# A change to a kernel

A Trainium2 kernel in Tile for eight cores. Each change is traced through the code before it is run; then its result is given, and at the end why.

## The inputs

From the reference program:

~~~python
D_MODEL = 1024
BATCH = 1
SEQ = 256
DEPTH = 2
CHUNK = 64
Q_BLOCK = 128
A_HEADS = 8
A_HEAD_DIM = 64
A_WIDTH = A_HEADS * A_HEAD_DIM
B_WIDTH = 512
CONV_WIDTH = 3
C_HEADS = 4
C_KEY_DIM = 64
C_VAL_DIM = 128
C_KEY_WIDTH = C_HEADS * C_KEY_DIM
C_VAL_WIDTH = C_HEADS * C_VAL_DIM
C_LOWRANK = 16
C_GATE_TEMP = 16.0
N_BRANCHES = 3
D_FF = 2816
N_EXPERTS = 8
TOP_K = 2
N_DENSE = (DEPTH + 1) // 2
N_MOE = DEPTH // 2
EPS = 1e-6
IN_SIZES = (A_WIDTH, A_WIDTH, A_WIDTH, A_HEADS,
            B_WIDTH, B_WIDTH, B_WIDTH,
            C_KEY_WIDTH, C_KEY_WIDTH, C_VAL_WIDTH, C_LOWRANK, C_VAL_WIDTH)
IN_COLS = sum(IN_SIZES)
kernel_name = "hybrid_fox_conv_gla_moe_block"
_drawn_inputs = setup_float32
def setup_float32(seed: int = 0) -> dict:
    key = jax.random.key(0)
    ks = jax.random.split(key, 24)
    def nrm(k, shape, scale):
        return scale * jax.random.normal(k, shape, jnp.float32)
    D = D_MODEL
    return {
        "x": nrm(ks[0], (BATCH, SEQ, D), 1.0),
        "g_mix": 1.0 + nrm(ks[1], (DEPTH, D), 0.02),
        "w_in": nrm(ks[2], (DEPTH, D, IN_COLS), D ** -0.5),
        "b_f": 4.0 + nrm(ks[3], (DEPTH, A_HEADS), 0.1),
        "conv_w": nrm(ks[4], (DEPTH, CONV_WIDTH, B_WIDTH), CONV_WIDTH ** -0.5),
        "w_a2": nrm(ks[5], (DEPTH, C_LOWRANK, C_KEY_WIDTH), C_LOWRANK ** -0.5),
        "b_a": nrm(ks[6], (DEPTH, C_KEY_WIDTH), 0.1),
        "g_gla": 1.0 + nrm(ks[7], (DEPTH, C_VAL_WIDTH), 0.02),
        "w_pa": nrm(ks[8], (DEPTH, A_WIDTH, D), A_WIDTH ** -0.5),
        "w_pb": nrm(ks[9], (DEPTH, B_WIDTH, D), B_WIDTH ** -0.5),
        "w_pc": nrm(ks[10], (DEPTH, C_VAL_WIDTH, D), C_VAL_WIDTH ** -0.5),
        "w_gate": nrm(ks[11], (DEPTH, D, N_BRANCHES * D), D ** -0.5),
        "b_gate": nrm(ks[12], (DEPTH, N_BRANCHES * D), 0.1),
        "w_o": nrm(ks[13], (DEPTH, D, D), D ** -0.5),
        "g_ffn": 1.0 + nrm(ks[14], (DEPTH, D), 0.02),
        "ffn_w1": nrm(ks[15], (N_DENSE, D, D_FF), D ** -0.5),
        "ffn_w3": nrm(ks[16], (N_DENSE, D, D_FF), D ** -0.5),
        "ffn_w2": nrm(ks[17], (N_DENSE, D_FF, D), D_FF ** -0.5),
        "w_router": nrm(ks[18], (N_MOE, D, N_EXPERTS), D ** -0.5),
        "moe_w1": nrm(ks[19], (N_MOE, N_EXPERTS, D, D_FF), D ** -0.5),
        "moe_w3": nrm(ks[20], (N_MOE, N_EXPERTS, D, D_FF), D ** -0.5),
        "moe_w2": nrm(ks[21], (N_MOE, N_EXPERTS, D_FF, D), D_FF ** -0.5),
        "g_final": 1.0 + nrm(ks[22], (D,), 0.02),
    }
def setup_float32(seed=0):
    import zlib
    import numpy as np
    out = dict(_drawn_inputs(seed))
    spreads = {}
    factors = {'g_gla': 2.827, 'g_final': 2.825}
    for name, (base, spread) in spreads.items():
        noise = np.random.default_rng([zlib.crc32(name.encode()), seed]).standard_normal(out[name].shape)
        drawn = base * np.exp(spread * noise) if base else spread * noise
        out[name] = __import__('jax').numpy.asarray(drawn.astype(out[name].dtype))
    for name, factor in factors.items():
        out[name] = (out[name] * factor).astype(out[name].dtype)
    return out
def setup_inputs():
    return {k: jnp.asarray(v).astype(jnp.bfloat16) for k, v in setup_float32(0).items()}
~~~

## The kernel

This version passes the check below. Parts that the changes do not touch are left out, as marked.

~~~python
from contextlib import nullcontext
import concourse.bass as bass
from concourse import mybir
BF = mybir.dt.bfloat16
F16 = mybir.dt.float16
F32 = mybir.dt.float32
I32 = mybir.dt.int32
U16 = mybir.dt.uint16
NOSYNC = mybir.DependencyInfo(mybir.DependencyClass.NoSync, mybir.DependencyReason.DATA)
U32 = mybir.dt.uint32
ACT = mybir.ActivationFunctionType
ALU = mybir.AluOpType
AX = mybir.AxisListType
CORES = ("core_a", "core_b", "hbm")
GROUP = [list(range(8))]
SYNC = mybir.DependencyInfo(mybir.DependencyClass.Sync, mybir.DependencyReason.DATA)
WINDOW = 2400
EPS = 1e-6
NEG = -1.0e30
def input_shard_spec():
    return {
        "w_pa": (None, None, CORES),
# ... lines 23 to 32 left out
def kernel(tc, ins, outs):
    nc = tc.nc
    out = outs[0]
    pid = nc.partition_id()
    half = pid % 2
    ctxs = []
    def pool(name, **kw):
        p = tc.tile_pool(name=name, bufs=1, **kw)
        ctxs.append(p)
        return p.__enter__()
# ... lines 43 to 47 left out
    junk = p_jk.__enter__().tile([128, 512], F32, name="junk")
    p_ps = tc.psum_pool(name="psum", bufs=7)
    psum = [p_ps.__enter__()]
    def ps(dt=F32):
        return psum[0].tile([128, 512 if dt == F32 else 1024], dt, tag="ps", name="ps")
    order = tc.manual_schedule(engines={mybir.EngineType.PE, mybir.EngineType.SP})
    order.__enter__()
    LNEXP = "natural_log_exp_and_others"
    preload = nc.scalar.preload_act_table_set(LNEXP)
    last_preload = [preload]
    def lnexp_after(prev):
        with tc.issue_after(prev.ins):
            last_preload[0] = nc.scalar.preload_act_table_set(LNEXP)
    def act_ln(*a, **k):
        i = nc.scalar.activation(*a, **k)
        tc.add_manual_dep(i.ins, last_preload[0].ins.name, NOSYNC, reason="table")
        return i
    ident = cst.tile([128, 128], F16, name="ident")
    ident32 = cst.tile([128, 128], F32, name="ident32")
    identb = cst.tile([128, 128], BF, name="identb")
    ones32 = cst.tile([128, 128], F32, name="ones32")
    onesb = cst.tile([128, 128], BF, name="onesb")
    ones16 = cst.tile([128, 128], F16, name="ones16")
# ... lines 71 to 78 left out
    def load(dst, src, ns):
        i = nc.sync.dma_start(out=dst, in_=src)
        if not paced[0]:
            return
        t = 0
        for j in range(len(flight) - 1, -1, -1):
            t += flight[j][1]
            if t > WINDOW:
                tc.add_manual_dep(i.ins, flight[j][0], SYNC, reason="pace")
                break
        flight.append((i.ins.name, ns))
    x_in = act.tile([128, 2, 1024], BF, tag="E", name="x_in")
# ... lines 91 to 93 left out
    def load_a(l, eng, p):
        w = ins["w_in"][l].rearrange("(k p) c -> p k c", p=128)
        waf = wts.tile([128, 8, 17], BF, name=f"waf{l}")
        wa2 = wts.tile([16, 64], BF, name=f"wa2{l}")
        eng.dma_start(out=waf[:, :, 0:16], in_=w[:, :, 4104:4120])
        eng.dma_start(out=wa2[:], in_=ins["w_a2"][l][:, bass.ds((p // 2) * 64, 64)])
        eng.dma_start(out=waf[:, :, 16:17], in_=w[:, :, bass.ds(p + 1536, 1)])
        return waf, wa2
    pa = nc.scalar.partition_id()
    A0 = load_a(0, nc.scalar, pa)
    prm = cst.tile([64, 128], BF, name="prm")
# ... lines 105 to 112 left out
    zb = cst.tile([128, 2, 65], BF, name="zb")
# ... lines 114 to 116 left out
    negm = cst.tile([128, 128], BF, name="negm")
    utri = cst.tile([128, 128], F32, name="utri")
    bmask = cst.tile([128, 128], F32, name="bmask")
# ... lines 120 to 123 left out
    nutri = cst.tile([128, 256], F16, name="nutri")
    nc.gpsimd.tensor_scalar_mul(nutri[:, 0:128], utri[:], -1.0)
    nc.vector.memset(nutri[:, 128:256], -1.0)
    ustr = cst.tile([128, 128], F16, name="ustr")
# ... lines 128 to 130 left out
    UR = cst.tile([128, 256], F16, name="UR")
# ... lines 132 to 135 left out
    epst = cst.tile([128, 1], F32, name="epst")
    nc.vector.memset(epst[:], EPS)
    iota8 = cst.tile([128, 2, 8], F32, name="iota8")
    nc.gpsimd.iota(iota8[:], pattern=[[0, 2], [1, 8]], base=0, channel_multiplier=0, allow_small_or_imprecise_dtypes=True)
    iotas = cst.tile([128, 256], F16, name="iotas")
    nc.gpsimd.iota(iotas[:], pattern=[[1, 256]], base=0, channel_multiplier=0, allow_small_or_imprecise_dtypes=True)
    q16 = cst.tile([128, 256], F16, name="q16")
    k16 = cst.tile([128, 256], F16, name="k16")
    qt16 = cst.tile([128, 256], F16, name="qt16")
    S16 = cst.tile([128, 4, 128], F16, name="S16")
    zp = cst.tile([64, 258], F16, name="zp")
    for t in (q16, k16, qt16):
        nc.vector.memset(t[64:128, :], 0.0)
    zro = cst.tile([128, 128], F16, name="zro")
# ... lines 150 to 152 left out
    gfb = cst.tile([128, 128], BF, name="gfb")
# ... lines 154 to 156 left out
    def load_mixer(l):
        W = {}
        w = ins["w_in"][l].rearrange("(k p) c -> p k c", p=128)
        wi = wts.tile([128, 8, 768], BF, tag=f"wi{l}", name="wi")
# ... lines 161 to 171 left out
    def load_merge(l, W):
        wm = wts.tile([128, 5632], BF, tag=f"wm{l}", name="wm")
# ... lines 174 to 193 left out
    ffw = wts.tile([128, 8, 2, 352], BF, tag="ffw", name="ffw")
# ... lines 195 to 198 left out
    fw2 = wts.tile([128, 3, 1024], BF, tag="fw2", name="fw2")
# ... lines 200 to 203 left out
    wr = wts.tile([128, 8, 8], BF, name="wr")
# ... lines 205 to 207 left out
    mw2t = [wts.tile([128, n, 1024], BF, tag=tag, name="mw2t") for n, tag in ((6, "wi0"), (5, "wm0"), (5, "ffw"), (6, "wi1"))]
    mw2 = [t[:, j] for t, n in zip(mw2t, (6, 5, 5, 6)) for j in range(n)]
    mw = []
    for fb in range(11):
        t = wts.tile([128, 2, 8, 256], BF, name=f"mw{fb}")
        for w in range(2):
            for q in range(4):
                load(t[:, w, 2 * q:2 * q + 2], mwv[w][:, 2 * q:2 * q + 2, fb * 256:(fb + 1) * 256], 400)
        mw.append(t)
        for f in (2 * fb, 2 * fb + 1):
            load(mw2[f], mw2v[:, f], 800)
    def warm(n):
        for _ in range(n):
            nc.tensor.matmul(junk[:].rearrange("p (a b) -> p a b", a=4), identb[:], onesb[:].unsqueeze(1).to_broadcast([128, 4, 128]), start=True, stop=True)
    gcols = lambda base: prT[:, base:base + 8].unsqueeze(2)
    aT_copy = []
    def make_wz(l, A, after=None):
        waf, wa2 = A
        pt = ps(BF)
        for k in range(8):
            nc.tensor.transpose(pt[0:16, k * 128:(k + 1) * 128], waf[:, k, 0:16], identb[:])
        aT = act.tile([16, 1024], BF, tag="E" if l else "D", name="aT")
        if after is None:
            aT_copy.append(nc.vector.tensor_copy(aT[:], pt[0:16, :]))
        else:
            with tc.issue_after(after.ins):
                nc.vector.tensor_copy(aT[:], pt[0:16, :])
        pw = ps()
        for k in range(8):
            nc.tensor.matmul(pw[:, k * 64:(k + 1) * 64], aT[:, k * 128:(k + 1) * 128], wa2[:], start=True, stop=True)
        wz = act.tile([128, 8, 65], F16, tag="wz", name="wz")
        pv = pw[:].rearrange("p (k c) -> p k c", k=8)
        if l == 0:
            nc.vector.tensor_copy(wz[:, :, 1:65], pv)
            nc.vector.tensor_copy(wz[:, :, 0:1], waf[:, :, 16:17])
        else:
            with tc.issue_after(after.ins):
                nc.vector.tensor_mul(wz[:, :, 1:65], pv, gcols(8).to_broadcast([128, 8, 64]))
                nc.vector.tensor_mul(wz[:, :, 0:1], waf[:, :, 16:17], gcols(8))
        return wz
    warm(6)
    wz0 = make_wz(0, A0)
    pp = ps(BF)
    nc.tensor.transpose(pp[:, 0:64], prm[:], identb[0:64, 0:64])
    prT = cst.tile([128, 64], F32, name="prT")
    nc.vector.tensor_copy(prT[:], pp[:, 0:64])
    g_mix = lambda l, k: prT[:, l * 8 + k:l * 8 + k + 1]
    g_ffn = lambda l, k: prT[:, 16 + l * 8 + k:17 + l * 8 + k]
    b_gate = lambda l, b: prT[:, 32 + l * 3 + b:33 + l * 3 + b]
    g_gla = lambda l: prT[:, 38 + l:39 + l]
    conv_w = lambda l, t: prT[0:64, 40 + l * 3 + t:41 + l * 3 + t]
    xss = cst.tile([128, 2], F32, name="xss")
    xr = cst.tile([128, 2], F32, name="xr")
    xsq = act.tile([128, 2, 1024], BF, tag="sq", name="xsq")
    for t in range(2):
        nc.scalar.activation(xsq[:, t], x_in[:, t], ACT.Square, accum_out=xss[:, t:t + 1])
        act_ln(xr[:, t:t + 1], xss[:, t:t + 1], ACT.Ln, bias=epst[:], scale=1.0 / 1024)
        nc.scalar.activation(xr[:, t:t + 1], xr[:, t:t + 1], ACT.Exp, scale=-0.5)
    x_own = act.tile([128, 256], F32, name="x_own")
    xoc = act.tile([128, 2, 128], BF, name="xoc")
    nc.gpsimd.tensor_copy(xoc[:], x_in[:].rearrange("p t (r c) -> p t r c", r=8)[:, :, bass.ds(pid, 1), :].rearrange("p t a c -> p t (a c)"))
    xn = act.tile([128, 2, 1024], F16, tag="xall", name="xn")
    with tc.issue_after(aT_copy[0].ins):
        for t in range(2):
            nc.vector.tensor_scalar_mul(xn[:, t], x_in[:, t], xr[:, t:t + 1])
    h0 = act.tile([128, 8, 256], F16, tag="h", name="h0")
    for kk in range(4):
        pt = ps(F16)
        ptv = pt[:].rearrange("p (k t) -> p k t", k=4)
        for k2 in range(2):
            for t in range(2):
                k = kk * 2 + k2
                nc.tensor.transpose(ptv[:, k2, t * 128:(t + 1) * 128], xn[:, t, k * 128:(k + 1) * 128], ident[:])
        nc.vector.tensor_scalar_mul(h0[:, 2 * kk, :], ptv[:, 0, :], g_mix(0, 2 * kk))
        nc.scalar.mul(h0[:, 2 * kk + 1, :], ptv[:, 1, :], g_mix(0, 2 * kk + 1))
    cur = {}
    def open_exchanges(*dsts):
        c = tc.collective(replica_groups=GROUP, shared_outs=[d[:] for d in dsts], sems=len(dsts))
        cc = c.__enter__()
        cur.update(ctx=c, cc=cc, left=list(zip(dsts, cc.sems)))
    cdg = cst.tile([64, 2, 3, 128], F16, name="cdg")
    nc.gpsimd.memset(cdg[:].rearrange("p a b c -> p (a b c)"), 0.0)
    for l in range(2):
        for t in range(3):
            nc.gpsimd.tensor_scalar_mul(cdg[:, l, t, 64:128], ident[0:64, 0:64], conv_w(l, t))
    def send(src, **kw):
        dst, recv = cur["left"].pop(0)
        return dst, recv, cur["cc"].remote_dma_broadcast_einops(dst[:], src, remote_sem=recv, **kw)
    def receive(sent):
        dst, recv, inc = sent
        cur["cc"].wait_inc(recv, inc, acquire=[dst[:]])
        if not cur["left"]:
            cur["ctx"].__exit__(None, None, None)
        return dst
    def exchange(src, **kw):
        return receive(send(src, **kw))
    def allgather(src):
        return exchange(src, repeat="R p f -> S p R f")
    new_oall = lambda: act.tile([128, 8, 384], F16, tag="D", name="oall")
    new_mall = lambda: act.tile([128, 8, 256], F16, tag="E", name="mall")
    new_xall = lambda: act.tile([128, 8, 256], F16, tag="xall", name="xall")
    def squares(xall, lg=None, pl=None):
        sq = act.tile([128, 8, 256], BF, tag="sq", name="sq")
        nc.scalar.activation(sq[:, 0:3], xall[:, 0:3], ACT.Square)
        nc.vector.tensor_mul(sq[:, 3:5], xall[:, 3:5], xall[:, 3:5])
        if lg is not None:
            nc.vector.tensor_copy(lg[:].rearrange("p a b -> p (a b)"), pl[:, 0:16])
        nc.vector.tensor_mul(sq[:, 5:8], xall[:, 5:8], xall[:, 5:8])
        return sq
    rt_i = [None]
    def rms_tok(sq, pr=None):
        pr = ps() if pr is None else pr
        for t in range(2):
            for k in range(8):
                nc.tensor.matmul(pr[:, t:t + 1], sq[:, k, t * 128:(t + 1) * 128], onesb[:, 0:1], start=(k == 0), stop=(k == 7))
        rl = act.tile([128, 2], F32, tag="rl", name="rl")
        act_ln(rl[:], pr[:, 0:2], ACT.Ln, bias=epst[:], scale=1.0 / 1024)
        rt = act.tile([128, 2], F32, tag="rt", name="rt")
        rt_i[0] = nc.scalar.activation(rt[:], rl[:], ACT.Exp, scale=-0.5)
        return rt, rl
    def rms_row(rt):
        dg = act.tile([128, 2, 128], F16, tag="dg", name="dg")
        pr = ps()
        for t in range(2):
            nc.vector.tensor_scalar_mul(dg[:, t], ident[:], rt[:, t:t + 1])
            nc.tensor.matmul(pr[:, t * 128:(t + 1) * 128], ones16[:], dg[:, t], start=True, stop=True)
        rr = act.tile([128, 256], F16, tag="rr", name="rr")
        nc.scalar.copy(rr[:], pr[:, 0:256])
        return rr
    def sigmoid_chain(dst, src, tmp):
        nc.scalar.activation(tmp, src, ACT.Exp, scale=-1.0)
        act_ln(tmp, tmp, ACT.Ln, bias=1.0)
        nc.scalar.activation(dst, tmp, ACT.Exp, scale=-1.0)
    def mixer(l, raw, W, wz, normed, mid):
        tp = tc.tile_pool(name=f"mix{l}", bufs=1, reuse_waits="tile")
        tmp = tp.__enter__()
        wi, wg = W["wi"], W["wg"]
        if not normed:
            wi = wi[:].bitcast(F16)
            wg = wg.bitcast(F16)
        hf = slice(64, 128)
        r3 = lambda a: a.rearrange("p (t c) -> p t c", t=2)
        def proj(c0, m, src, sel=None):
            p = ps()
            n = 256 if sel is None else 128
            for k in range(8):
                nc.tensor.matmul(p[0:m, 0:n], wi[:, k, c0:c0 + m], src[:, k, :] if sel is None else src[:, k, bass.ds(sel, 128)], start=(k == 0), stop=(k == 7))
            return p
        msg = act.tile([128, 384], F16, tag="msg", name="msg")
        hd = half * 128
        if not normed:
            sq = squares(raw)
        pzf = ps()
        for t in range(2):
            for k in range(8):
                nc.tensor.matmul(pzf[:, t * 65:t * 65 + 65], raw[:, k, t * 128:(t + 1) * 128], wz[:, k, :], start=(k == 0), stop=(k == 7))
        V = tmp.tile([128, 2, 192], F16, tag="V", name="V")
        def vproj(t):
            pv = ps()
            for k in range(8):
                nc.tensor.matmul(pv[:, 0:192], raw[:, k, t * 128:(t + 1) * 128], wi[:, k, 256:448], start=(k == 0), stop=(k == 7))
            return pv
        if not normed:
            rt, _ = rms_tok(sq)
            pv0 = vproj(0)
        u = tmp.tile([128, 2, 65], F32, tag="u", name="u")
        au = tmp.tile([128, 2, 65], F32, tag="au", name="au")
        lf = tmp.tile([128, 2, 65], F16, tag="lf", name="lf")
        zbl = zb[:, l, :]
        if normed:
            nc.vector.tensor_add(u[:], r3(pzf[:, 0:130]), zbl.unsqueeze(1).to_broadcast([128, 2, 65]))
        else:
            for t in range(2):
                nc.vector.scalar_tensor_tensor(u[:, t], pzf[:, t * 65:t * 65 + 65], rt[:, t:t + 1], zbl, ALU.mult, ALU.add)
        nc.scalar.activation(au[:], u[:], ACT.Abs)
        nc.scalar.activation(au[:], au[:], ACT.Exp, scale=-1.0)
        act_ln(au[:], au[:], ACT.Ln, bias=1.0)
        nc.vector.scalar_tensor_tensor(lf[:], u[:], 0.0, au[:], ALU.min, ALU.subtract)
        lfb = tmp.tile([128, 2, 128], F16, tag="lfb", name="lfb")
        nc.gpsimd.tensor_copy(lfb[:], lf[:, :, 0:1].to_broadcast([128, 2, 128]))
        p0 = proj(0, 128, raw)
        if normed:
            h = raw
            nc.scalar.mul(q16[0:64, :], p0[0:64, 0:256], 0.125)
            nc.vector.tensor_copy(k16[0:64, :], p0[hf, 0:256])
        else:
            rr = rms_row(rt)
            nc.scalar.mul(V[:, 0, :], pv0[:, 0:192], rt[:, 0:1])
            h = act.tile([128, 8, 256], F16, tag="h", name="h")
            for j in range(4):
                s2 = slice(2 * j, 2 * j + 2)
                eng = nc.gpsimd if j == 3 else nc.vector
                eng.tensor_mul(h[:, s2, :], raw[:, s2, :], rr[:].unsqueeze(1).to_broadcast([128, 2, 256]))
            nc.vector.scalar_tensor_tensor(q16[0:64, :], p0[0:64, 0:256], 0.125, rr[0:64], ALU.mult, ALU.mult)
            nc.vector.tensor_mul(k16[0:64, :], p0[hf, 0:256], rr[hf])
        pb = ps()
        EE = tmp.tile([64, 768], F32, tag="gz", name="EE")
        E = EE[:, 0:512].rearrange("p (t b c) -> p t b c", t=2, b=2)
        enb = EE[:, 512:768].rearrange("p (t c) -> p t c", t=2)
        pbv = pb[0:64, :].rearrange("p (t b c) -> p t b c", t=2, b=2)
        def decays():
            for t in range(2):
                nc.tensor.matmul(pb[0:64, t * 256:(t + 1) * 256], lf[:, t, 1:65], UR[:], start=True, stop=True)
            nc.scalar.activation(E, pbv, ACT.Exp, scale=1.0 / 16)
            nc.scalar.activation(enb, pbv[:, :, 0, :], ACT.Exp, scale=-1.0 / 16)
        if not normed:
# ... lines 414 to 417 left out
        cks = tmp.tile([64, 2, 128], F32, tag="cks", name="cks")
# ... lines 419 to 424 left out
        qt32 = tmp.tile([64, 256], F32, tag="qt32", name="qt32")
        kt32 = tmp.tile([64, 256], F32, tag="kt32", name="kt32")
        ks16 = tmp.tile([64, 256], F16, tag="ks16", name="ks16")
# ... lines 428 to 442 left out
        cgs = tmp.tile([64, 256], F32, tag="cks2", name="cgs")
# ... lines 444 to 447 left out
        ksT = tmp.tile([128, 2, 64], F16, tag="ksT", name="ksT")
# ... lines 449 to 453 left out
        am = tmp.tile([128, 2, 128], F16, tag="am", name="am")
        nc.vector.tensor_mul(am[:], r3(pA[:, 0:256]), bmask[:].unsqueeze(1).to_broadcast([128, 2, 128]))
        pt_, sm_ = [], []
        for qt in range(2):
            nk = 128 * (qt + 1)
            nm = tmp.tile([128, 1], F32, tag=f"nm{qt}", name="nm")
            nc.vector.tensor_reduce(nm[:], ss[qt][:, 0:nk], axis=AX.X, op=ALU.max, negate=True)
            p = tmp.tile([128, 256], F16, tag=f"p{qt}", name="p")
            sm = tmp.tile([128, 1], F32, tag=f"sm{qt}", name="sm")
# ... lines 463 to 470 left out
        S32 = tmp.tile([64, 2, 128], F32, tag="S32", name="S32")
# ... lines 472 to 477 left out
        rc = tmp.tile([128, 128], F32, tag="au", name="rc")
        rg = tmp.tile([128, 128], F32, tag="u", name="rg")
        sg = tmp.tile([128, 128], F32, tag="sg", name="sg")
# ... lines 481 to 486 left out
        bgs = tmp.tile([128, 256], F32, tag="c1", name="bgs")
# ... lines 488 to 494 left out
        sqo = tmp.tile([128, 128], BF, tag="sqo", name="sqo")
# ... lines 496 to 505 left out
        pT = tmp.tile([128, 3, 128], F16, tag="pT", name="pT")
# ... lines 507 to 511 left out
        ro = tmp.tile([128, 128], F32, tag="ro", name="ro")
# ... lines 513 to 516 left out
        last = nc.vector.tensor_mul(msg[:, 256:384], sg[:], ro[:])
        oall = allgather(msg[:])
        gz = tmp.tile([128, 3, 256], F32, tag="gz", name="gz")
# ... lines 520 to 536 left out
        for hv in range(2):
            ts = slice(hv * 128, hv * 128 + 128)
            for r in range(8):
                nc.tensor.matmul(pab[0][hv][:, 0:128], W["wab"][0:64, r, :], oall[0:64, r, ts], start=(r == 0), stop=(r == 7))
                nc.tensor.matmul(pab[1][hv][:, 0:128], W["wab"][64:128, r, :], oall[64:128, r, ts], start=(r == 0), stop=(r == 7))
        warm(12)
        m1 = [tmp.tile([128, 256], F16, tag=t, name="m1") for t in ("p0", "p1", "am")]
        mm = act.tile([128, 256], F16, tag="mm", name="mm")
        nc.vector.tensor_mul(m1[2][:], pc_[:, 0:256], gz[:, 2, :])
        for hv in range(2):
            ts = slice(hv * 128, hv * 128 + 128)
            for b in range(2):
                nc.vector.tensor_mul(m1[b][:, ts], pab[b][hv][:, 0:128], gz[:, b, ts])
                if b == 0:
                    nc.vector.tensor_add(m1[0][:, ts], m1[0][:, ts], m1[2][:, ts])
            last = nc.vector.tensor_add(mm[:, ts], m1[0][:, ts], m1[1][:, ts])
        mall = allgather(mm[:])
        mid(last)
        px = ps()
        for r in range(8):
            nc.tensor.matmul(px[:, 0:256], W["wo"][:, r, :], mall[:, r, :], start=(r == 0), stop=(r == 7))
        tp.__exit__(None, None, None)
        return px
    gx = [None]
    def gather_x(px, fill=11):
        xm = act.tile([128, 256], F16, tag="xm", name="xm")
        nc.vector.tensor_add(xm[:], px[:, 0:256], x_own[:])
        gx[0] = nc.vector.tensor_add(x_own[:], px[:, 0:256], x_own[:])
        xall = allgather(xm[:])
        warm(fill)
        return xall
    def scale_rows(after, dst, src, base):
        with tc.issue_after(after.ins):
            for k in range(8):
                nc.vector.tensor_scalar_mul(dst(k), src(k), prT[:, base + k:base + k + 1])
    f16w = ffw[:].bitcast(F16)
    px = mixer(0, h0, W0, wz0, True, lambda after: scale_rows(
        after,
        lambda k: f16w[:, k].rearrange("p a b -> p (a b)"), lambda k: ffw[:, k].rearrange("p a b -> p (a b)"), 16))
    xall = gather_x(px)
    tp = tc.tile_pool(name="ffn", bufs=1, reuse_waits="tile")
    tmp = tp.__enter__()
    sq = squares(xall)
    hds = []
    for j, n in enumerate((128, 128, 96)):
        p1, p3 = ps(), ps()
        for k in range(8):
            nc.tensor.matmul(p1[0:n, 0:256], f16w[:, k, 0, j * 128:j * 128 + n], xall[:, k, :], start=(k == 0), stop=(k == 7))
        if j == 0:
            rt, _ = rms_tok(sq)
        for k in range(8):
            nc.tensor.matmul(p3[0:n, 0:256], f16w[:, k, 1, j * 128:j * 128 + n], xall[:, k, :], start=(k == 0), stop=(k == 7))
        if j == 0:
            rr = rms_row(rt)
        un = tmp.tile([128, 256], F32, tag=f"un{j % 2}", name="un")
        nc.vector.tensor_mul(un[0:n, :], p1[0:n, 0:256], rr[0:n])
        sl = tmp.tile([128, 256], F16, tag=f"sl{j % 2}", name="sl")
        si = nc.scalar.activation(sl[0:n, :], un[0:n, :], ACT.Silu)
        nc.vector.tensor_mul(sl[0:n, :], sl[0:n, :], rr[0:n])
        hd = tmp.tile([128, 256], F16, name=f"hid{j}")
        nc.vector.tensor_mul(hd[0:n, :], sl[0:n, :], p3[0:n, 0:256])
        hds.append(hd)
    lnexp_after(si)
    part = tmp.tile([128, 8, 256], F16, name="part")
    open_exchanges(act.tile([128, 8, 256], F16, tag="D", name="prv"), new_xall())
    pfs = [ps() for _ in range(4)]
    def down(j, d):
        n = (128, 128, 96)[j]
        nc.tensor.matmul(pfs[d // 2][:, (d % 2) * 256:(d % 2) * 256 + 256], fw2[0:n, j, d * 128:(d + 1) * 128], hds[j][0:n, :], start=(j == 0 and d % 2 == 0), stop=(j == 2 and d % 2 == 1))
# ... lines 606 to 608 left out
    for d2 in range(4):
# ... lines 610 to 612 left out
        if d2 % 2:
            last = nc.vector.tensor_copy(part[:, 2 * d2:2 * d2 + 2, :], pv)
        else:
            nc.scalar.copy(part[:, 2 * d2:2 * d2 + 2, :], pv)
    prv = exchange(part[:], rearrange="R p S f -> S p R f")
    tp.__exit__(None, None, None)
    wi1h = W1["wi"][:].bitcast(F16)
    wm1h = W1["wm"][:].bitcast(F16)
    wz1 = make_wz(1, A1, last)
    scale_rows(last, lambda k: wi1h[:, k], lambda k: W1["wi"][:, k], 8)
    warm(8)
    px = ps()
    for r in range(8):
        nc.tensor.matmul(px[:, 0:256], ident[:], prv[:, r, :], start=(r == 0), stop=(r == 7))
    xall = gather_x(px)
    scale_rows(gx[0], lambda k: wm1h[:, k * 384:(k + 1) * 384], lambda k: W1["wm"][:, k * 384:(k + 1) * 384], 8)
    wrg = act.tile([128, 8, 8], F16, name="wrg")
    def before_moe(after):
        with tc.issue_after(after.ins):
            nc.vector.tensor_mul(wrg[:], wr[:], gcols(24).to_broadcast([128, 8, 8]))
    px = mixer(1, xall, W1, wz1, False, before_moe)
    xall = gather_x(px, 8)
    p_ps.__exit__(None, None, None)
    pZ = tc.psum_pool(name="psz", bufs=1)
    ctxs.append(pZ)
    zpool = pZ.__enter__()
    Z = [zpool.tile([128, 512], F32, name=f"Z{i}") for i in range(7)]
    def zero(z):
        nc.tensor.matmul(z[:], zro[:], S16[:].rearrange("p a b -> p (a b)"), start=True, stop=True)
    for z in Z[0:3]:
        zero(z)
    tmp = pool("moe", reuse_waits="tile")
    pl = Z[6][:, 0:16]
    for t in range(2):
        for k in range(8):
            nc.tensor.matmul(pl[:, t * 8:t * 8 + 8], xall[:, k, t * 128:(t + 1) * 128], wrg[:, k, :], start=(k == 0), stop=(k == 7))
    lg = tmp.tile([128, 2, 8], F32, name="lg")
    sq = squares(xall, lg, pl)
    htk = act.tile([128, 2, 8, 128], F16, tag="h", name="htk")
    ptk = [Z[4][:].bitcast(F16), Z[5][:].bitcast(F16)]
    for t in range(2):
        for k in range(8):
            nc.tensor.transpose(ptk[t][:, k * 128:(k + 1) * 128], xall[:, k, t * 128:(t + 1) * 128], ident[:])
    rt, rl = rms_tok(sq, Z[6][:, 32:34])
    for kk in range(2):
        for t in range(2):
            with tc.issue_after(rt_i[0].ins) if (kk, t) != (0, 0) else nullcontext():
                nc.scalar.copy(htk[:, t, kk * 4:kk * 4 + 4, :], ptk[t][:, kk * 512:kk * 512 + 512].rearrange("p (a b) -> p a b", a=4))
    rtb = tmp.tile([128, 2], BF, name="rtb")
    rtf = tmp.tile([128, 2], F32, name="rtf")
    nc.gpsimd.tensor_copy(rtb[:], rt[:])
    nc.gpsimd.tensor_copy(rtf[:], rtb[:])
    mx = tmp.tile([128, 2, 8], F32, name="mx")
    mi = tmp.tile([128, 2, 8], U32, name="mi")
    for t in range(2):
        nc.vector.max(mx[:, t, :], lg[:, t, :])
        nc.vector.max_index(mi[:, t, :], mx[:, t, :], lg[:, t, :])
    ti = tmp.tile([128, 2, 2], F32, name="ti")
    nc.vector.tensor_copy(ti[:], mi[:, :, 0:2])
    eq1 = tmp.tile([128, 2, 8], F32, name="eq1")
    eq2 = tmp.tile([128, 2, 8], F32, name="eq2")
    msk = tmp.tile([128, 2, 8], F16, name="msk")
    gate = tmp.tile([128, 2, 8], F32, name="gate")
    b8 = lambda a: a.to_broadcast([128, 2, 8])
    nc.vector.tensor_tensor(eq1[:], iota8[:], b8(ti[:, :, 0:1]), ALU.is_equal)
    nc.vector.tensor_tensor(eq2[:], iota8[:], b8(ti[:, :, 1:2]), ALU.is_equal)
    nc.vector.tensor_add(msk[:], eq1[:], eq2[:])
    pp = Z[3][:, 0:24]
    nc.tensor.matmul(pp[:, 0:8], ustr[:], msk[:, 0, :], start=True, stop=True)
    nc.tensor.matmul(pp[:, 8:16], ustr[:], msk[:, 1, :], start=True, stop=False)
    nc.tensor.matmul(pp[:, 8:16], ones16[:], msk[:, 0, :], start=False, stop=True)
    nc.tensor.matmul(pp[:, 16:24], ones16[:], msk[:, 0, :], start=True, stop=False)
    nc.tensor.matmul(pp[:, 16:24], ones16[:], msk[:, 1, :], start=False, stop=True)
    zero(Z[4])
    zero(Z[5])
    warm(2)
    slot = tmp.tile([128, 2, 8], F32, name="slot")
    sl1 = tmp.tile([128, 2, 8], F32, name="sl1")
    nc.vector.scalar_tensor_tensor(sl1[:].rearrange("p a b -> p (a b)"), pp[:, 0:16], 1.0, msk[:].rearrange("p a b -> p (a b)"), ALU.add, ALU.mult)
    nc.vector.tensor_scalar_add(slot[:], sl1[:], -1.0)
    own = tmp.tile([128, 2], F32, name="own")
    nc.vector.tensor_copy(own[:].unsqueeze(2), slot[:, :, bass.ds(pid, 1)])
    G = tmp.tile([128, 2, 256], BF, name="G")
    for t in range(2):
        nc.vector.tensor_scalar(G[:, t, :], iotas[:], own[:, t:t + 1], rtf[:, t:t + 1], ALU.is_equal, ALU.mult)
    ni = tmp.tile([1, 1], I32, name="ni")
    nc.vector.tensor_scalar_max(ni[:], pp[0:1, 16:24][:, bass.ds(pid, 1)], 64.0)
    nreg = nc.tensor.value_load(ni[0:1, 0:1], min_val=64, max_val=256)
    sreg = nc.tensor.shape_register(0)
    mv = nc.tensor.move_shape([sreg], [[(1, nreg)]])
    def dmm(o, w, r, **kw):
        i = nc.tensor.matmul(o.shape_from_register(sreg), w, r.shape_from_register(sreg), **kw)
        tc.add_manual_dep(i.ins, mv.ins.name, NOSYNC, reason="shape register")
        return i
    zero(Z[3])
    hgt = act.tile([128, 8, 256], BF, tag="E", name="hgt")
    for k in range(8):
        if k == 4:
            warm(2)
        o = Z[k % 4][:, (k // 4) * 256:(k // 4) * 256 + 256]
        for t in range(2):
            dmm(o, htk[:, t, k, :], G[:, t, :], start=(t == 0), stop=(t == 1))
        if k % 2:
            nc.scalar.mul(hgt[:, k, :], o, g_ffn(1, k))
        else:
            lasth = nc.vector.tensor_scalar_mul(hgt[:, k, :], o, g_ffn(1, k))
    wgt = tmp.tile([128, 2, 2], F32, name="wgt")
    dd = tmp.tile([128, 2, 1], F32, name="dd")
    nc.vector.tensor_sub(dd[:], mx[:, :, 1:2], mx[:, :, 0:1])
    nc.vector.tensor_mul(dd[:], dd[:], rt[:].unsqueeze(2))
    nc.scalar.activation(dd[:], dd[:], ACT.Exp)
    warm(2)
    den = tmp.tile([128, 2, 1], F32, name="den")
    nc.vector.tensor_scalar_add(den[:], dd[:], 1.0)
    nc.vector.reciprocal(wgt[:, :, 0:1], den[:])
    nc.vector.tensor_mul(wgt[:, :, 1:2], dd[:], wgt[:, :, 0:1])
    nc.vector.tensor_mul(gate[:], eq1[:], b8(wgt[:, :, 0:1]))
    nc.vector.tensor_mul(eq2[:], eq2[:], b8(wgt[:, :, 1:2]))
    nc.vector.tensor_add(gate[:], gate[:], eq2[:])
    Sc = [act.tile([128, 4, 2, 256], F16, tag=t, name="Sc") for t in ("xall", "sq")]
    def scatter(e, z, eng):
        p = z.bitcast(F16)
        for st in range(2):
            for t in range(2):
                nc.tensor.transpose(p[:, st * 256 + t * 128:st * 256 + t * 128 + 128], ohs[e][:, t, st * 128:(st + 1) * 128], ident[:])
        eng(Sc[e // 4][:, e % 4], p[:, 0:512].rearrange("p (a b) -> p a b", a=2))
    ohs = []
    def onehot(e, after):
        oh = tmp.tile([128, 2, 256], F16, name=f"oh{e}")
        for t in range(2):
            with tc.issue_after(after.ins):
                nc.vector.tensor_scalar(oh[:, t, :], iotas[:], slot[:, t, e:e + 1], gate[:, t, e:e + 1], ALU.is_equal, ALU.mult)
        ohs.append(oh)
    hid = wts.tile([128, 22, 256], BF, tag="wm1", name="hidm")
    def down_moe(f):
        for d in range(8):
            dmm(Z[d // 2][:, (d % 2) * 256:(d % 2) * 256 + 256], mw2[f][:, d * 128:(d + 1) * 128], hid[:, f, :], start=(f == 0 and d % 2 == 0), stop=(f == 21 and d % 2 == 1))
    for f in range(22):
        fb, c0 = f // 2, (f % 2) * 128
        z = Z[4 + f % 2]
        p1, p3 = z[:, 0:256], z[:, 256:512]
        for k in range(8):
            dmm(p1, mw[fb][:, 0, k, c0:c0 + 128], hgt[:, k, :], start=(k == 0), stop=(k == 7))
        for k in range(8):
            dmm(p3, mw[fb][:, 1, k, c0:c0 + 128], hgt[:, k, :], start=(k == 0), stop=(k == 7))
        sl = tmp.tile([128, 256], F32, tag=f"sl{f % 2}", name="sl")
        si = nc.scalar.activation(sl[:], p1, ACT.Silu)
        hm = nc.vector.tensor_mul(hid[:, f, :], sl[:], p3)
        if 2 <= f < 10:
            onehot(f - 2, hm)
        if f == 3:
            open_exchanges(act.tile([128, 8, 128], F16, tag="D", name="yall0"), tmp.tile([128, 8, 128], F16, name="yall1"), act.tile([128, 8, 260], U16, tag="h", name="fall"))
        if f in (6, 10, 14):
            scatter((f - 6) // 4, Z[6][:, 0:256], nc.scalar.copy)
        if f >= 2:
            down_moe(f - 2)
    down_moe(20)
    down_moe(21)
    yt = act.tile([128, 2, 8, 128], F16, tag="E", name="yt")
    ysb = [wts.tile([128, 8, 128], F16, tag=tag, name="ysb") for tag in ("fw2", "mw0")]
    acopy, vcopy = nc.scalar.copy, nc.vector.tensor_copy
    def to_yt(b, st):
        (vcopy if b % 2 else acopy)(yt[:, st, 2 * b:2 * b + 2], Z[b][:].rearrange("p (a b) -> p a b", a=2)[:, :, st * 128:(st + 1) * 128])
    def turn(st, hf_, z):
        p2 = z[:].bitcast(F16)
        for d in range(4):
            nc.tensor.transpose(p2[:, d * 128:(d + 1) * 128], yt[:, st, hf_ * 4 + d], ident[:])
        return p2
    def to_ysb(st, hf_, p2):
        for q, eng in enumerate((acopy, vcopy)):
            eng(ysb[st][:, hf_ * 4 + 2 * q:hf_ * 4 + 2 * q + 2], p2[:, q * 256:q * 256 + 256].rearrange("p (a b) -> p a b", a=2))
    pat = "R p S f -> S p R f"
    for b in range(4):
        to_yt(b, 0)
    to_ysb(0, 0, turn(0, 0, Z[4]))
    to_yt(0, 1)
    to_yt(1, 1)
    to_ysb(0, 1, turn(0, 1, Z[5]))
    send0 = send(ysb[0][:], rearrange=pat)
    to_yt(2, 1)
    to_yt(3, 1)
    to_ysb(1, 0, turn(1, 0, Z[6]))
    to_ysb(1, 1, turn(1, 1, Z[0]))
    send1 = send(ysb[1][:], rearrange=pat)
    pfs = [Z[1], Z[2]]
    for t in range(2):
        nc.tensor.matmul(pfs[t][:, 0:128], x_own[:, t * 128:(t + 1) * 128], ident32[:], start=True, stop=False)
    for e, z, eng in ((3, Z[3], vcopy), (4, Z[4], acopy), (5, Z[5], vcopy), (6, Z[6], acopy), (7, Z[0], vcopy)):
        scatter(e, z[:, 0:256], eng)
    ya = [receive(send0), receive(send1)]
    fmu = tmp.tile([128, 260], U16, name="fmu")
    fm = fmu[:, 0:256].bitcast(F16)
    sqf = tmp.tile([128, 256], F32, tag="sl0", name="sqf")
    ssf = fmu[:, 256:260].bitcast(F32)
    for st in range(2):
        for t in range(2):
            for e in range(8):
                nc.tensor.matmul(pfs[t][:, 0:128], Sc[e // 4][:, e % 4, st, t * 128:(t + 1) * 128], ya[st][:, e, :], start=False, stop=(e == 7 and st == 1))
    for t in range(2):
        tt = slice(t * 128, (t + 1) * 128)
        nc.vector.tensor_mul(fm[:, tt], pfs[t][:, 0:128], gfb[:])
        lastq = nc.scalar.activation(sqf[:, tt], pfs[t][:, 0:128], ACT.Square, accum_out=ssf[:, t:t + 1])
    with tc.issue_after(lastq.ins):
        last_preload[0] = nc.scalar.preload_act_table_set("abs_reciprocal_sqrt_and_small")
    fall = allgather(fmu[:])
    fal16 = fall[:, :, 0:256].bitcast(F16)
    rf = tmp.tile([128, 2], F32, name="rf")
    nc.vector.tensor_reduce(rf[:], fall[:, :, 256:260].bitcast(F32).rearrange("p r t -> p t r"), axis=AX.X, op=ALU.add)
    act_ln(rf[:], rf[:], ACT.Abs_reciprocal_sqrt, bias=epst[:], scale=1.0 / 1024)
    of = act.tile([128, 2, 8, 128], BF, tag="E", name="of")
    ov = out[0].rearrange("(t p) d -> p t d", p=128)
    for hh in range(2):
# ... lines 825 to 827 left out
        nc.sync.dma_start(out=ov[:, 0, c4], in_=of[:, 0, r4].rearrange("p r c -> p (r c)"))
    nc.scalar.mul(of[:, 1, 0:4], fal16[:, 0:4, 128:256], rf[:, 1:2])
    nc.scalar.dma_start(out=ov[:, 1, 0:512], in_=of[:, 1, 0:4].rearrange("p r c -> p (r c)"))
    nc.vector.tensor_scalar_mul(of[:, 1, 4:8], fal16[:, 4:8, 128:256], rf[:, 1:2])
    nc.sync.dma_start(out=ov[:, 1, 512:1024], in_=of[:, 1, 4:8].rearrange("p r c -> p (r c)"))
    order.__exit__(None, None, None)
    for c in reversed(ctxs):
        c.__exit__(None, None, None)
~~~

## The check

Each version is built for the chip and then run in the instruction-level simulator with its race detector on. The run must end, and the outputs must be finite and agree with the reference within bounds. A version can fail by a data race, a semaphore race, a deadlock, NaN or inf, wrong values, a read of memory that it has not written, or a refusal by the build. The simulator fills memory that was never written with NaN and refuses most reads of bytes that still belong to an earlier tile. Tile gives a tile its slot at its first write; tiles of one tag take their slots in the order in which the code first writes them, while other ready work may be reordered; a deadlock over slots is found when the kernel is built.

## Change 1, to the kernel above

~~~diff
--- before.py
+++ after.py
@@ -310,9 +310,13 @@
         sq = act.tile([128, 8, 256], BF, tag="sq", name="sq")
         nc.scalar.activation(sq[:, 0:3], xall[:, 0:3], ACT.Square)
         nc.vector.tensor_mul(sq[:, 3:5], xall[:, 3:5], xall[:, 3:5])
-        if lg is not None:
-            nc.vector.tensor_copy(lg[:].rearrange("p a b -> p (a b)"), pl[:, 0:16])
-        nc.vector.tensor_mul(sq[:, 5:8], xall[:, 5:8], xall[:, 5:8])
+        if lg is None:
+            nc.vector.tensor_mul(sq[:, 5:8], xall[:, 5:8], xall[:, 5:8])
+        else:
+            last = nc.vector.tensor_mul(sq[:, 5], xall[:, 5], xall[:, 5])
+            nc.gpsimd.tensor_mul(sq[:, 6:8], xall[:, 6:8], xall[:, 6:8])
+            with tc.issue_after(last.ins):
+                nc.vector.tensor_copy(lg[:].rearrange("p a b -> p (a b)"), pl[:, 0:16])
         return sq
     rt_i = [None]
     def rms_tok(sq, pr=None):
@@ -627,9 +631,11 @@
     xall = gather_x(px)
     scale_rows(gx[0], lambda k: wm1h[:, k * 384:(k + 1) * 384], lambda k: W1["wm"][:, k * 384:(k + 1) * 384], 8)
     wrg = act.tile([128, 8, 8], F16, name="wrg")
+    gdiag = act.tile([128, 8, 128], F16, name="gdiag")
     def before_moe(after):
         with tc.issue_after(after.ins):
             nc.vector.tensor_mul(wrg[:], wr[:], gcols(24).to_broadcast([128, 8, 8]))
+            nc.vector.tensor_mul(gdiag[:], ident[:].unsqueeze(1).to_broadcast([128, 8, 128]), gcols(24).to_broadcast([128, 8, 128]))
     px = mixer(1, xall, W1, wz1, False, before_moe)
     xall = gather_x(px, 8)
     p_ps.__exit__(None, None, None)
@@ -639,8 +645,7 @@
     Z = [zpool.tile([128, 512], F32, name=f"Z{i}") for i in range(7)]
     def zero(z):
         nc.tensor.matmul(z[:], zro[:], S16[:].rearrange("p a b -> p (a b)"), start=True, stop=True)
-    for z in Z[0:3]:
-        zero(z)
+    warm(3)
     tmp = pool("moe", reuse_waits="tile")
     pl = Z[6][:, 0:16]
     for t in range(2):
@@ -649,19 +654,18 @@
     lg = tmp.tile([128, 2, 8], F32, name="lg")
     sq = squares(xall, lg, pl)
     htk = act.tile([128, 2, 8, 128], F16, tag="h", name="htk")
-    ptk = [Z[4][:].bitcast(F16), Z[5][:].bitcast(F16)]
-    for t in range(2):
-        for k in range(8):
-            nc.tensor.transpose(ptk[t][:, k * 128:(k + 1) * 128], xall[:, k, t * 128:(t + 1) * 128], ident[:])
+    ptk = [Z[i][:].bitcast(F16)[:, 0:512] for i in range(4)]
+    def to_htk(j, eng):
+        return eng(htk[:, j // 2, (j % 2) * 4:(j % 2) * 4 + 4, :], ptk[j].rearrange("p (a b) -> p a b", a=4))
+    for j in range(4):
+        for k4 in range(4):
+            k = (j % 2) * 4 + k4
+            nc.tensor.matmul(ptk[j][:, k4 * 128:(k4 + 1) * 128], xall[:, k, (j // 2) * 128:(j // 2) * 128 + 128], gdiag[:, k, :], start=True, stop=True)
+    to_htk(0, nc.scalar.copy)
+    lastc = to_htk(1, nc.scalar.copy)
     rt, rl = rms_tok(sq, Z[6][:, 32:34])
-    for kk in range(2):
-        for t in range(2):
-            with tc.issue_after(rt_i[0].ins) if (kk, t) != (0, 0) else nullcontext():
-                nc.scalar.copy(htk[:, t, kk * 4:kk * 4 + 4, :], ptk[t][:, kk * 512:kk * 512 + 512].rearrange("p (a b) -> p a b", a=4))
-    rtb = tmp.tile([128, 2], BF, name="rtb")
-    rtf = tmp.tile([128, 2], F32, name="rtf")
-    nc.gpsimd.tensor_copy(rtb[:], rt[:])
-    nc.gpsimd.tensor_copy(rtf[:], rtb[:])
+    with tc.issue_after(rt_i[0].ins):
+        last_preload[0] = nc.scalar.preload_act_table_set("silu_and_others")
     mx = tmp.tile([128, 2, 8], F32, name="mx")
     mi = tmp.tile([128, 2, 8], U32, name="mi")
     for t in range(2):
@@ -676,27 +680,29 @@
     b8 = lambda a: a.to_broadcast([128, 2, 8])
     nc.vector.tensor_tensor(eq1[:], iota8[:], b8(ti[:, :, 0:1]), ALU.is_equal)
     nc.vector.tensor_tensor(eq2[:], iota8[:], b8(ti[:, :, 1:2]), ALU.is_equal)
-    nc.vector.tensor_add(msk[:], eq1[:], eq2[:])
-    pp = Z[3][:, 0:24]
+    lastm = nc.vector.tensor_add(msk[:], eq1[:], eq2[:])
+    with tc.issue_after(lastm.ins):
+        to_htk(2, nc.vector.tensor_copy)
+        to_htk(3, nc.vector.tensor_copy)
+    pp = Z[5][:, 0:24]
     nc.tensor.matmul(pp[:, 0:8], ustr[:], msk[:, 0, :], start=True, stop=True)
     nc.tensor.matmul(pp[:, 8:16], ustr[:], msk[:, 1, :], start=True, stop=False)
     nc.tensor.matmul(pp[:, 8:16], ones16[:], msk[:, 0, :], start=False, stop=True)
     nc.tensor.matmul(pp[:, 16:24], ones16[:], msk[:, 0, :], start=True, stop=False)
     nc.tensor.matmul(pp[:, 16:24], ones16[:], msk[:, 1, :], start=False, stop=True)
-    zero(Z[4])
-    zero(Z[5])
-    warm(2)
+    zero(Z[0])
+    zero(Z[1])
     slot = tmp.tile([128, 2, 8], F32, name="slot")
     sl1 = tmp.tile([128, 2, 8], F32, name="sl1")
+    ni = tmp.tile([1, 1], I32, name="ni")
+    nc.vector.tensor_scalar_max(ni[:], pp[0:1, 16:24][:, bass.ds(pid, 1)], 64.0)
     nc.vector.scalar_tensor_tensor(sl1[:].rearrange("p a b -> p (a b)"), pp[:, 0:16], 1.0, msk[:].rearrange("p a b -> p (a b)"), ALU.add, ALU.mult)
     nc.vector.tensor_scalar_add(slot[:], sl1[:], -1.0)
     own = tmp.tile([128, 2], F32, name="own")
     nc.vector.tensor_copy(own[:].unsqueeze(2), slot[:, :, bass.ds(pid, 1)])
     G = tmp.tile([128, 2, 256], BF, name="G")
     for t in range(2):
-        nc.vector.tensor_scalar(G[:, t, :], iotas[:], own[:, t:t + 1], rtf[:, t:t + 1], ALU.is_equal, ALU.mult)
-    ni = tmp.tile([1, 1], I32, name="ni")
-    nc.vector.tensor_scalar_max(ni[:], pp[0:1, 16:24][:, bass.ds(pid, 1)], 64.0)
+        nc.vector.tensor_scalar(G[:, t, :], iotas[:], own[:, t:t + 1], rt[:, t:t + 1], ALU.is_equal, ALU.mult)
     nreg = nc.tensor.value_load(ni[0:1, 0:1], min_val=64, max_val=256)
     sreg = nc.tensor.shape_register(0)
     mv = nc.tensor.move_shape([sreg], [[(1, nreg)]])
@@ -704,28 +710,24 @@
         i = nc.tensor.matmul(o.shape_from_register(sreg), w, r.shape_from_register(sreg), **kw)
         tc.add_manual_dep(i.ins, mv.ins.name, NOSYNC, reason="shape register")
         return i
+    zero(Z[2])
     zero(Z[3])
     hgt = act.tile([128, 8, 256], BF, tag="E", name="hgt")
     for k in range(8):
-        if k == 4:
-            warm(2)
-        o = Z[k % 4][:, (k // 4) * 256:(k // 4) * 256 + 256]
         for t in range(2):
-            dmm(o, htk[:, t, k, :], G[:, t, :], start=(t == 0), stop=(t == 1))
+            dmm(Z[k // 2][:, (k % 2) * 256:(k % 2) * 256 + 256], htk[:, t, k, :], G[:, t, :], start=(t == 0), stop=(t == 1))
         if k % 2:
-            nc.scalar.mul(hgt[:, k, :], o, g_ffn(1, k))
-        else:
-            lasth = nc.vector.tensor_scalar_mul(hgt[:, k, :], o, g_ffn(1, k))
+            (nc.vector.tensor_copy if k in (1, 5) else nc.scalar.copy)(hgt[:, k - 1:k + 1, :], Z[k // 2][:].rearrange("p (a b) -> p a b", a=2))
+    zero(Z[4])
+    zero(Z[5])
+    warm(3)
     wgt = tmp.tile([128, 2, 2], F32, name="wgt")
     dd = tmp.tile([128, 2, 1], F32, name="dd")
     nc.vector.tensor_sub(dd[:], mx[:, :, 1:2], mx[:, :, 0:1])
     nc.vector.tensor_mul(dd[:], dd[:], rt[:].unsqueeze(2))
-    nc.scalar.activation(dd[:], dd[:], ACT.Exp)
-    warm(2)
-    den = tmp.tile([128, 2, 1], F32, name="den")
-    nc.vector.tensor_scalar_add(den[:], dd[:], 1.0)
-    nc.vector.reciprocal(wgt[:, :, 0:1], den[:])
-    nc.vector.tensor_mul(wgt[:, :, 1:2], dd[:], wgt[:, :, 0:1])
+    act_ln(dd[:], dd[:], ACT.Tanh, scale=0.5)
+    nc.vector.tensor_scalar(wgt[:, :, 0:1], dd[:], -0.5, 0.5, ALU.mult, ALU.add)
+    nc.vector.tensor_scalar(wgt[:, :, 1:2], dd[:], 0.5, 0.5, ALU.mult, ALU.add)
     nc.vector.tensor_mul(gate[:], eq1[:], b8(wgt[:, :, 0:1]))
     nc.vector.tensor_mul(eq2[:], eq2[:], b8(wgt[:, :, 1:2]))
     nc.vector.tensor_add(gate[:], gate[:], eq2[:])
@@ -762,17 +764,19 @@
             onehot(f - 2, hm)
         if f == 3:
             open_exchanges(act.tile([128, 8, 128], F16, tag="D", name="yall0"), tmp.tile([128, 8, 128], F16, name="yall1"), act.tile([128, 8, 260], U16, tag="h", name="fall"))
-        if f in (6, 10, 14):
-            scatter((f - 6) // 4, Z[6][:, 0:256], nc.scalar.copy)
+        if f in (6, 8, 10, 12, 14):
+            scatter((f - 6) // 2, Z[6][:, 0:256], nc.scalar.copy)
         if f >= 2:
             down_moe(f - 2)
     down_moe(20)
     down_moe(21)
     yt = act.tile([128, 2, 8, 128], F16, tag="E", name="yt")
     ysb = [wts.tile([128, 8, 128], F16, tag=tag, name="ysb") for tag in ("fw2", "mw0")]
+    last_y = [None, None]
     acopy, vcopy = nc.scalar.copy, nc.vector.tensor_copy
     def to_yt(b, st):
-        (vcopy if b % 2 else acopy)(yt[:, st, 2 * b:2 * b + 2], Z[b][:].rearrange("p (a b) -> p a b", a=2)[:, :, st * 128:(st + 1) * 128])
+        with tc.issue_after(last_y[b % 2].ins) if st else nullcontext():
+            (vcopy if b % 2 else acopy)(yt[:, st, 2 * b:2 * b + 2], Z[b][:].rearrange("p (a b) -> p a b", a=2)[:, :, st * 128:(st + 1) * 128])
     def turn(st, hf_, z):
         p2 = z[:].bitcast(F16)
         for d in range(4):
@@ -780,24 +784,22 @@
         return p2
     def to_ysb(st, hf_, p2):
         for q, eng in enumerate((acopy, vcopy)):
-            eng(ysb[st][:, hf_ * 4 + 2 * q:hf_ * 4 + 2 * q + 2], p2[:, q * 256:q * 256 + 256].rearrange("p (a b) -> p a b", a=2))
+            last_y[q] = eng(ysb[st][:, hf_ * 4 + 2 * q:hf_ * 4 + 2 * q + 2], p2[:, q * 256:q * 256 + 256].rearrange("p (a b) -> p a b", a=2))
     pat = "R p S f -> S p R f"
     for b in range(4):
         to_yt(b, 0)
     to_ysb(0, 0, turn(0, 0, Z[4]))
-    to_yt(0, 1)
-    to_yt(1, 1)
     to_ysb(0, 1, turn(0, 1, Z[5]))
     send0 = send(ysb[0][:], rearrange=pat)
-    to_yt(2, 1)
-    to_yt(3, 1)
+    for b in range(4):
+        to_yt(b, 1)
     to_ysb(1, 0, turn(1, 0, Z[6]))
     to_ysb(1, 1, turn(1, 1, Z[0]))
     send1 = send(ysb[1][:], rearrange=pat)
     pfs = [Z[1], Z[2]]
     for t in range(2):
         nc.tensor.matmul(pfs[t][:, 0:128], x_own[:, t * 128:(t + 1) * 128], ident32[:], start=True, stop=False)
-    for e, z, eng in ((3, Z[3], vcopy), (4, Z[4], acopy), (5, Z[5], vcopy), (6, Z[6], acopy), (7, Z[0], vcopy)):
+    for e, z, eng in ((5, Z[5], vcopy), (6, Z[4], acopy), (7, Z[3], vcopy)):
         scatter(e, z[:, 0:256], eng)
     ya = [receive(send0), receive(send1)]
     fmu = tmp.tile([128, 260], U16, name="fmu")
~~~

### Trace

1. The hunks, in order.
- `squares`: the lg path splits the last three blocks into vector `sq[:, 5]` and gpsimd `sq[:, 6:8]`, and the `lg` copy follows `last`.
- `gdiag = act.tile([128, 8, 128], F16)`: a new tag in `act`, written in `before_moe`.
- The early `zero` of Z0..Z2 becomes `warm(3)`.
- `ptk` moves from Z4, Z5 to Z0..Z3, 512 F16 columns each. Transposes become `nc.tensor.matmul` against `gdiag`. The rtb/rtf tiles go, and the silu table is preloaded.
- `pp` moves from Z3 to Z5, zeros of Z0 and Z1 come later, `ni` is computed earlier, and G takes `rt`.
- hgt pairs share bank `Z[k // 2]` and leave by plain copies. Z2..Z5 are zeroed nearby.
- The top-2 weights come from Tanh.
- Scatter runs at f = 6, 8, 10, 12, 14. `to_yt` is reordered through `last_y`, and the tail scatters only 5, 6, 7.

2. `squares`. `last` is a vector instruction, and the lg copy is a vector instruction too. GpSimd reads `xall` and writes `sq`, both in SBUF, so no PSUM operand reaches it. Blocks 0:3, 3:5, 5 and 6:8 cover all eight. Tile orders the readers in `rms_tok`.

3. Does `gdiag` fit? All printed pools except PSUM live in SBUF for the whole kernel, while `mix`, `ffn` and `moe` take turns. The Trainium skill's SBUF page gives 224 KiB less 16 KiB descriptor scratch, about 208 KiB per partition. The margin needs a byte sum, with tiles padded to 32 bytes.
- `wts`: mw 11 × 8192 = 90112; wi0, wi1 24576 (the six-row mw2t of 12288 fits); wm0, wm1 22528 (hidm is 11264); ffw 11264; fw2 6144; waf 2 × 288; wa2 2 × 128; wr 128. Sum 155584.
- `act` before: E, sq, xall 12288; D 6144; h 4160 (from `fall`); wz 1056; x_own 1024; xoc 512; rl, rt 64; dg, rr 1024; msg 768; mm, xm 1024; wrg 128. Sum 28192.
- `cst`: six identities and ones 2048; prm 256; zb 288; negm 256; utri, bmask 1024; nutri 512; ustr 256; UR 512; epst 32; iota8 64; iotas 512; q16, k16, qt16 1536; S16 1024; zp 544; zro, gfb, prT 768; xss, xr 64; cdg 1536. Sum 11232.

4. The `mix` pool, open at the same time: V 768, u 544, au 544, lf 288, lfb 512, gz 3072, cks 1024, qt32 1024, kt32 1024, ks16 512, cks2 1024, ksT 256, am 512, nm0/nm1 64, p0/p1 1024, sm0/sm1 64, S32 1024, sg 512, c1 1024, sqo 256, pT 768, ro 512. Sum 16352.
Before the change: 155584 + 28192 + 11232 + 16352 = 211360, which leaves about 1,500 bytes under the limit of about 212,800. The change adds 8 × 128 × 2 = 2048 bytes for `gdiag`, under its own tag, so it shares nothing. The new total is 213408, about 600 bytes above the limit. Tiles in left-out lines could only raise it, and the baseline agrees with being just inside. Padding does not supply the excess: it accounts for roughly 400 bytes, so an unpadded total would sit within a few hundred bytes of the limit, which leaves some doubt.

5. The new matmul: `nc.tensor.matmul(ptk[j][:, ...], xall[...], gdiag[:, k, :], start=True, stop=True)`, where `ptk[j]` is `Z[j][:].bitcast(F16)[:, 0:512]`. Is an F16 output legal? The Trainium skill's PSUM page says that on trn2 TensorE writes fp32, except transposes, which write the input dtype. The old code called `nc.tensor.transpose` with an F16 output and was inside the exception. The new call is an ordinary multiply by a diagonal that is not the identity, so it is outside it. This is a second operand the hardware rule does not allow. Whether the builder checks it is not shown.

6. Arithmetic of this part: `xall.T @ diag(g)` gives the transposed block scaled by g_ffn(1, k), from `gcols(24)`, which is prT 24..31. The later `g_ffn(1, k)` scale is dropped accordingly, so hgt would be right. `gdiag` is written in `before_moe`, which `mixer(1, ...)` calls, before the first read.

7. Banks. ptk0..3 fill Z0..Z3 and are copied out into `htk`. `zero(Z[0])`, `zero(Z[1])`, then Z2 and Z3, write after those copies by Tile's dependencies. For k = 0 and 1 the dynamic matmuls write columns 0..n and 256..256+n of Z0; the rest hold zeros, so whole-bank copies read written data. k = 7 ends in Z3. Two groups in one bank run one after the other, so a second `start` clears no open sum. `pp` in Z5 is read by `ni` and `sl1` before `zero(Z[5])`. Z4 receives its first write at `zero(Z[4])`, ahead of f = 0.

8. Scalars and gates. `rt` is F32 and `own` is F32, so both pointer scalars of G share a dtype; losing the bf16 rounding is small. 1/(1+e^d) = 0.5 − 0.5·tanh(d/2), and the second weight is 0.5 + 0.5·tanh(d/2). Both lines match. The `act_ln` edge is to the silu preload.

9. Scatter. At f, e = (f−6)//2 gives 0..4; `onehot(f - 2)` makes e = 4 at f = 6, so its data exists at f = 14. The tail does 5, 6, 7 in Z5, Z4, Z3, and Z3 is free after `to_yt(3, 1)`. `last_y` is set by two `to_ysb` calls before any st = 1 call; index 0 is scalar and 1 vector, matching `b % 2`. No cycle appears.

10. Weighing. The build comes first: `gdiag` brings the printed tiles to 213408 bytes against about 212,800, and the F16 output of a plain matmul breaks the trn2 output rule. Both point to a refusal, met before any simulated value. The remaining hunks trace clean. The doubt is whether the exact limit and the builder's dtype check bite; the forecast is a refused build.

Verdict before the run: the build refuses it (chance of passing: 30 in 100).

### Result

The version was refused by the build.

~~~text
AssertionError: matmul output must be fp32 out.dtype=float16
~~~

## Trying a fix

Step 5 found it: `out.dtype=float16` is the output of the plain matmul into `ptk[j]`, a `bitcast(F16)` view made by the new `ptk` line. An F32 view is needed. The excess of steps 3 and 4 remains, so `gdiag` takes the free tag "h" rather than its own.

~~~diff
--- before.py
+++ after.py
@@ -632,5 +632,5 @@
     scale_rows(gx[0], lambda k: wm1h[:, k * 384:(k + 1) * 384], lambda k: W1["wm"][:, k * 384:(k + 1) * 384], 8)
     wrg = act.tile([128, 8, 8], F16, name="wrg")
-    gdiag = act.tile([128, 8, 128], F16, name="gdiag")
+    gdiag = act.tile([128, 8, 128], F16, tag="h", name="gdiag")
     def before_moe(after):
         with tc.issue_after(after.ins):
@@ -655,5 +655,5 @@
     sq = squares(xall, lg, pl)
     htk = act.tile([128, 2, 8, 128], F16, tag="h", name="htk")
-    ptk = [Z[i][:].bitcast(F16)[:, 0:512] for i in range(4)]
+    ptk = [Z[i][:] for i in range(4)]
     def to_htk(j, eng):
         return eng(htk[:, j // 2, (j % 2) * 4:(j % 2) * 4 + 4, :], ptk[j].rearrange("p (a b) -> p a b", a=4))
~~~

Four blocks of 128 fp32 columns fill one 512-column bank, and `to_htk` casts to F16. The 2048 bytes of `gdiag` fit the 4160 of tag "h": mixer 1's `h` is likely last read before `before_moe`, and all 16 matmuls precede the first `htk` copy, so no slot cycle appears. The printed total returns to 211360. Remaining risks are Tanh in the preloaded silu set and hunks that no run has reached. Chance of passing: 77 in 100.

The patched version passed the check.

The run confirms that the F32 view satisfies the output rule; the patched version was not run on a chip. The patch cures the fault for the check. No run tried the F32 view with `gdiag` under its own tag, so it is not shown that space needed tag "h". "Free" and "likely last read" rest on left-out lines. The tag gives up an overlap: `to_htk(0, ...)` now waits for all 16 matmuls that read `gdiag`, not just its bank's four.

## Why change 1 failed

The deciding rule comes from the message and from the Trainium skill's PSUM page: on trn2 a matmul writes fp32 to PSUM, and only a transpose writes its input dtype. Before the change `ptk` was an F16 view as well, but `nc.tensor.transpose` filled it, which protected it; `scatter` and `turn` still rely on that. In the patched version the product stays fp32 in PSUM until `to_htk` converts it to the F16 `htk` while copying out.

On a chip. The build refuses this version, so no program exists and nothing reaches a chip.

The trace in hindsight. The forecast of a refused build was right, and step 5 decided it. Its open doubt, whether the builder checks the dtype, is settled by the message.

The sums of steps 3 and 4 recount as written, up to 213408, about 600 over the limit of about 212,800. That excess was never run: the assertion came instead, and the patched version shares tag "h", so its `gdiag` adds nothing to the total. Left-out lines may hold more tiles.

One sentence of step 4 is loose: "Padding does not supply the excess". The padding in the listed tiles is 416 bytes (for example 28 each in `zb`, `zp`, `epst` and `lf`), which is most but not all of the excess; unpadded, the sum is 212992. The forecast did not rest on it alone.

To carry over. When a PE transpose is replaced by an ordinary matmul, such as one with a scaled diagonal, check the dtype of the PSUM output view: on trn2 the 16-bit view that a transpose may write must become fp32 for a matmul.
